# A change to a kernel

A Trainium2 kernel in Tile. Each change is traced through the code before it is run; then its result is given, and at the end why.

## The inputs

From the reference program:

~~~python
D_MODEL = 1024
BATCH = 1
SEQ = 1024
DEPTH = 1
GRID_W = 64
HEAD_DIM = 64
N_HEADS_DIL = 8
N_HEADS_NA = 8
WIDTH_DIL = N_HEADS_DIL * HEAD_DIM
WIDTH_NA = N_HEADS_NA * HEAD_DIM
DIL_PATTERNS = ((128, 1), (512, 4), (2048, 16))
QUERY_BLOCK = 64
NA_ROWS_MAX = 8
NA_COLS = 16
T5_BUCKETS = 32
T5_MAX_DISTANCE = 1024
D_FF = 2816
CONV_WIDTH = 3
RMS_EPS = 1e-6
IN_SPLITS = (WIDTH_DIL, WIDTH_DIL, WIDTH_DIL, WIDTH_NA, WIDTH_NA, WIDTH_NA, D_MODEL, D_MODEL)
IN_COLS = sum(IN_SPLITS)
kernel_name = "hybrid_dilated_neighbourhood_gated_encoder"
_drawn_inputs = setup_inputs
def setup_inputs(seed: int = 0) -> dict:
    key = jax.random.key(seed)
    ks = jax.random.split(key, 20)
    f32 = jnp.float32
    nrm = lambda k, shape, s: (jax.random.normal(k, shape, f32) * s)
    return {
        "x": nrm(ks[0], (BATCH, SEQ, D_MODEL), 1.0),
        "c": nrm(ks[1], (BATCH, D_MODEL), 1.0),
        "w_ada": nrm(ks[2], (DEPTH, D_MODEL, 6 * D_MODEL), D_MODEL ** -0.5),
        "b_ada": nrm(ks[3], (DEPTH, 6 * D_MODEL), 0.02),
        "g_mix": 1.0 + nrm(ks[4], (DEPTH, D_MODEL), 0.02),
        "w_in": nrm(ks[5], (DEPTH, D_MODEL, IN_COLS), D_MODEL ** -0.5),
        "rel_bias": nrm(ks[6], (T5_BUCKETS, N_HEADS_DIL), 0.5),
        "na_rpb": nrm(ks[7], (DEPTH, N_HEADS_NA, 2 * NA_ROWS_MAX - 1, 2 * NA_COLS - 1), 0.5),
        "w_branch_dil": nrm(ks[8], (DEPTH, WIDTH_DIL, D_MODEL), WIDTH_DIL ** -0.5),
        "w_branch_na": nrm(ks[9], (DEPTH, WIDTH_NA, D_MODEL), WIDTH_NA ** -0.5),
        "w_out": nrm(ks[10], (DEPTH, D_MODEL, D_MODEL), D_MODEL ** -0.5),
        "g_ffn": 1.0 + nrm(ks[11], (DEPTH, D_MODEL), 0.02),
        "w_up": nrm(ks[12], (DEPTH, D_MODEL, 2 * D_FF), D_MODEL ** -0.5),
        "conv_w": nrm(ks[13], (DEPTH, CONV_WIDTH, 2 * D_FF), CONV_WIDTH ** -0.5),
        "conv_b": nrm(ks[14], (DEPTH, 2 * D_FF), 0.01),
        "w_down": nrm(ks[15], (DEPTH, D_FF, D_MODEL), D_FF ** -0.5),
        "g_final": 1.0 + nrm(ks[16], (D_MODEL,), 0.02),
    }
def setup_inputs(seed=0):
    import zlib
    import numpy as np
    out = dict(_drawn_inputs(seed))
    spreads = {}
    factors = {'g_mix': 8.0, 'g_ffn': 4.053, 'conv_b': 21.502, 'g_final': 8.289}
    for name, (base, spread) in spreads.items():
        noise = np.random.default_rng([zlib.crc32(name.encode()), seed]).standard_normal(out[name].shape)
        drawn = base * np.exp(spread * noise) if base else spread * noise
        out[name] = __import__('jax').numpy.asarray(drawn.astype(out[name].dtype))
    for name, factor in factors.items():
        out[name] = (out[name] * factor).astype(out[name].dtype)
    return out
~~~

## The kernel

This version passes the check below. Parts that the changes do not touch are left out, as marked.

~~~python
import contextlib
import math
import itertools
import numpy as np
import concourse.bass as bass
from concourse import mybir
FT = mybir.dt.float32
FR = mybir.dt.float32r
AF = mybir.ActivationFunctionType
OP = mybir.AluOpType
PSUM = bass.MemoryType.PSUM
DRAM = bass.MemoryType.DRAM
S = 1024
D = 1024
KT = 8
FF = 22
EPS = 1e-6
NEG = -1e30
BIG = 3.0e38
G = 3
NA_T0 = (0, 2, 6, 10)
NA_NC = (6, 8, 8, 6)
def hybrid_encoder(tc, xT, c, w_ada, small, w_in, w_v, p1_bias, p23_bias, na_bias, ln2_mult, ident, w_br, w_out,
# ... lines 24 to 26 left out
    const = tc.alloc_tile_pool(name="const", bufs=1)
    wpool = tc.alloc_tile_pool(name="w", bufs=2)
    dram = tc.alloc_tile_pool(name="scr", bufs=1, space=DRAM)
    def f(ap):
        return ap.bitcast(FT)
    cpool = tc.alloc_tile_pool(name="consts", bufs=1, side="right")
    ada = cpool.tile([128, 120], FT, name="ada")[:, :48]
    cols = const.tile([128, 80], FT, name="cols")
    cs, ones, sig = cols[:, 0:8], cols[:, 8:9], cols[:, 16:24]
    am1, am2 = cols[:, 24:32], cols[:, 32:40]
    idt = const.tile([128, 128], FT, name="idt")
    sp.dma_start(idt, ident)
    sm = const.tile([128, 256], FT, name="sm")[:, :248]
# ... lines 40 to 43 left out
    def split(raw, hi, lo, lo_eng):
        act.activation(hi, raw, AF.Copy)
        lo_eng.tensor_tensor(lo, raw, f(hi), OP.subtract)
    def w_load(src):
        raw = wpool.tile([128, KT, 128], FT, name="wraw")
        sp.dma_start(raw, src)
        return raw
    def w_split(raw, lo_eng):
        hi = wpool.tile([128, KT, 128], FR, name="whi")
        lo = wpool.tile([128, KT, 128], FR, name="wlo")
        split(raw, hi, lo, lo_eng)
        return hi, lo
    def weights(src, lo_eng):
        return w_split(w_load(src), lo_eng)
    def product(psum, w, moving, k0=0, n=KT, ks=None):
        whi, wlo = w
        for k in ks or range(n):
            mhi, mlo = moving(k)
            pe.matmul(psum, whi[:, k0 + k], mhi, start=k == 0, stop=False)
            pe.matmul(psum, whi[:, k0 + k], mlo, start=False, stop=False)
            pe.matmul(psum, wlo[:, k0 + k], mhi, start=False, stop=k == n - 1)
    halves = [slice(0, 512), slice(512, 1024)]
    hpool = tc.alloc_tile_pool(name="h", bufs=1, side="right")
    h = {}
    def add_sums(pcol, sq, first, last, n=4):
        for t in range(n):
            pe.matmul(pcol[:, t:t + 1], sq[:, t * 128:(t + 1) * 128], ones, start=first and t == 0,
                      stop=last and t == n - 1, skip_group_check=True)
    def rstd_of(pcol, n):
        r = wpool.tile([128, 64], FT, name="rs", bufs=2)
        dve.tensor_scalar(r[:, :n], pcol[:, :n], 1.0 / D, EPS, OP.mult, OP.add)
        act.activation(r[:, :n], r[:, :n], AF.Sqrt)
        dve.reciprocal(r[:, :n], r[:, :n])
        return r
    def bcast(r, psum_pool, tag, n=4):
        pb = psum_pool.tile([128, 512], FT, name="pbc", tag=tag)
        for t in range(n):
            pe.transpose(pb[:, t * 128:(t + 1) * 128], r[:, t:t + 1].to_broadcast([128, 128]), idt)
        return pb
    def h_tile(dtype=FR):
        return hpool.tile([128, 512], dtype, name="h", bufs=32)
    xpool = tc.alloc_tile_pool(name="xs", bufs=4, side="right", reuse_waits="tile")
    def x_tile():
        return xpool.tile([128, S], FT, name="x")
    va_s = dram.tile([S, 512], FT, name="vas")
    va_b = dram.tile([9, 128, 512], FT, name="vab")
    vb_c = dram.tile([S, 512], FT, name="vbc")
    va_f = va_b.rearrange("j p n -> (j p) n")
    vb_s = [va_s[0:384], va_s[384:896], va_f[0:512], va_f[512:896]]
    g_scr = dram.tile([16, 128, S], FT, name="gs")
    o_scr = [dram.tile([4, 128, S], FT, name=n) for n in ("oa", "ob")]
    tpool = tc.alloc_tile_pool(name="tv", bufs=1, reuse_waits="tile")
    early = tc.alloc_tile_pool(name="early", bufs=1, reuse_waits="tile")
    ps = tc.alloc_tile_pool(name="ps0", bufs=1, space=PSUM, reuse_waits="tile")
    def t16(tag, dtype=FR):
        return tpool.tile([128, KT, 512], dtype, name=tag)
    def small_tile():
        return early.tile([128, 512], FT, name="mt", bufs=5)
    def bank(i):
        return ps.tile([128, 512], FT, name=f"b{i}")
    def ada_sums(parts, pa, start=True, stop=True):
        for i, (w, col) in enumerate(parts):
            n = w.shape[1] // 128
            for m in range(n):
                pe.matmul(pa[:, m:m + 1], w[:, m * 128:(m + 1) * 128], col, start=start and i + m == 0,
                          stop=stop and i == len(parts) - 1 and m == n - 1, skip_group_check=True)
        return pa
    def ada_rows(rows, n=KT):
        acc, out = (t[:, :rows[0].shape[1]] for t in (bank(6), small_tile()))
        last = min(n, KT - 1)
        for t in range(last + 1):
            dst = out if t == last else acc
            col = ones if t == n else cs[:, t:t + 1]
            if t == 0:
                dve.tensor_scalar(dst, rows[t], col, None, OP.mult)
            else:
                dve.scalar_tensor_tensor(dst, rows[t], col, acc, OP.mult, OP.add)
            yield out
    def ada_scaled(rows, n=0):
        for t in range(n, KT):
            act.activation(rows[t], rows[t], AF.Copy, scale=cs[:, t:t + 1])
            if t > n:
                pool.tensor_tensor(rows[n], rows[n], rows[t], OP.add)
            yield rows[n]
    def through(gen):
        for out in gen:
            pass
        return out
    def ada_load(j, tag):
        if tag:
            tile = t16(tag, FT)
            tiles = [tile[:, t:t + 2] for t in range(0, KT, 2)]
        else:
            tiles = [x_tile().rearrange("p (a b) -> p a b", a=2) for _ in range(4)]
        for i, t in enumerate(tiles):
            sp.dma_start(t, w_ada[j][:, 2 * i:2 * i + 2])
        return [t[:, i] for t in tiles for i in range(2)]
    def ada_halves():
        tile = t16("t0", FT).rearrange("p t n -> p (t n)")
        src = w_ada[0].rearrange("p t n -> p (t n)")
        for i in range(2):
            for t in range(2):
                cc = slice(2048 * i + 1024 * t, 2048 * i + 1024 * t + 1024)
                sp.dma_start(tile[:, cc], src[:, cc])
            yield [tile[:, 2048 * i + 256 * t:2048 * i + 256 * t + 256] for t in range(KT)]
    def ada_bias(j, pa):
        cc = slice(4 * j, 4 * j + 4)
        dve.tensor_tensor(ada[:, cc], pa[:, :4], b_ada[:, cc], OP.add)
    def ada_chunk(j, acc, b):
        ada_bias(j, ada_sums([(acc, ones)], bank(b)))
    def x_load(hf):
        x = []
        for kp in range(4):
            t = x_tile() if hf == 0 else wpool.tile([128, S], FT, name=("whi", "wlo")[kp % 2])
            sp.dma_start(t.rearrange("p (a b) -> p a b", a=2), xT[hf, kp])
            x += [t[:, 512 * i:512 * i + 512] for i in range(2)]
        return x
    def normed(x, k, pb):
        dve.tensor_tensor(x[k], x[k], pb, OP.mult)
    def modulated(x, hf, k):
        hi, lo = h[hf, k] = h_tile(), h_tile()
        t = bank(7)
        act.activation(t, x[k], AF.Identity, bias=ada[:, k:k + 1], scale=am1[:, k:k + 1])
        act.activation(hi, t, AF.Copy)
        return lambda: dve.tensor_tensor(lo, t, f(hi), OP.subtract)
    def warm(n):
        for _ in range(n):
            pe.matmul(idle, idt, idt, start=True, stop=True)
    def piece_bias(ks, pa):
        n = len(ks)
        ks = slice(ks[0], ks[-1] + 1)
        cc = [t[:, 0:16].rearrange("p (j k) -> p j k", j=2)[:, :, ks] for t in (ada, b_ada)]
        dve.tensor_tensor(cc[0], pa[:, :2 * n].rearrange("p (j i) -> p j i", j=2), cc[1], OP.add)
        dve.scalar_tensor_tensor(am1[:, ks], cc[0][:, 1], 1.0, g_mix[:, ks], OP.add, OP.mult)
    def raw_tile(br):
        return early.tile([128, 2, 512], FT, name="vraw", bufs=2) if br else \
            wpool.tile([128, 2, 512], FT, name="wraw")
    def v_load(br, kp):
        raw = raw_tile(br)
        sp.dma_start(raw, w_v[br, kp])
        return raw
    def v_split(raw, br, kp):
        for i in range(2):
            split(raw[:, i], vw[br][0][:, 2 * kp + i], vw[br][1][:, 2 * kp + i], pool)
    def v_products(br, hf, k, banks, ts=range(4)):
        hi, lo = vw[br]
        for t in ts:
            p = banks[t]
            hhi, hlo = (x[:, t * 128:t * 128 + 128] for x in h[hf, k])
            pe.matmul(p, hhi, hi[:, k], start=k == 0, stop=False, skip_group_check=True)
            pe.matmul(p, hlo, hi[:, k], start=False, stop=False, skip_group_check=True)
            pe.matmul(p, hhi, lo[:, k], start=False, stop=k == KT - 1, skip_group_check=True)
    def v_out(br, hf, banks):
        for t in list(banks)[::2]:
            vs = raw_tile(br)
            for i in range(2):
                act.activation(vs[:, i], banks[t + i], AF.Copy)
            r0 = hf * 512 + t * 128
            sp.dma_start((va_s, vb_c)[br][r0:r0 + 256].rearrange("(a p) n -> p a n", p=128), vs)
    def va_chunks(cc):
        v4 = va_s.rearrange("(r t) n -> r t n", r=4)[:, :, cc]
        for r in range(4):
            sp.dma_start(va_b[1:8, 32 * r:32 * r + 32, cc], v4[r, 16:240].rearrange("(j p) n -> j p n", p=32))
        for j, t0 in ((0, 0), (8, 240)):
            sp.dma_start(va_b[j, 0:64, cc].rearrange("(r p) n -> r p n", r=4), v4[:, t0:t0 + 16])
    act.activation(sig, cs, AF.Sigmoid)
    dve.tensor_tensor(cs, cs, sig, OP.mult)
    with tc.manual_schedule(engines={e.engine for e in (sp, act, dve, pool, pe)}):
        x = [x_load(0)]
        halves0 = ada_halves()
        pieces = [((0,), next(halves0))]
        sp.dma_start(sm, small)
        rows, raws = {}, [[v_load(br, 0) for br in range(2)]]
        pieces.append(((1,), next(halves0)))
        next(halves0, None)
        for j in range(1, 4):
            pieces.append(((2 * j, 2 * j + 1), ada_load(j, ("t0", "t1")[j % 2])))
# ... lines 221 to 242 left out
        for _ in range(3):
            next(summed)
        through(ada_scaled(pieces[0][1], 6))
        r = wpool.tile([128, 64], FT, name="rs", bufs=2)
        dve.tensor_scalar(r[:, :4], pcol[:, :4], 1.0 / D, EPS, OP.mult, OP.add)
        act.activation(r[:, :4], r[:, :4], AF.Sqrt)
        next(summed)
        dve.reciprocal(r[:, :4], r[:, :4])
        warm(2)
        pb = ps.tile([128, 512], FT, name="pbc", tag="b5")
        def broadcast():
            for t in range(4):
                pe.transpose(pb[:, t * 128:(t + 1) * 128], r[:, t:t + 1].to_broadcast([128, 128]), idt)
# ... lines 256 to 259 left out
        pbs = early.tile([128, 512], FT, name="pbs")
# ... lines 261 to 269 left out
        for p, (ks, _) in enumerate(pieces):
# ... lines 271 to 275 left out
            for k in ks:
                low = modulated(x[0], 0, k)
                for _ in range(2):
                    next(summed)
                low()
            if p == 0:
# ... lines 282 to 313 left out
        pb = ps.tile([128, 512], FT, name="pbc", tag="b2")
        scaled, summed = ada_scaled(rows[5]), ada_rows(rows[6])
        lows, qk_raw, ended = [], [], {}
        def second(k):
            if k < KT:
                normed(x[1], k, pb)
            if k > 1:
                lows.pop(0)()
                ended[6] = next(summed)
            if 0 < k <= KT:
                lows.append(modulated(x[1], 1, k - 1))
                ended[5] = next(scaled)
        broadcast()
        for k in range(KT):
# ... lines 328 to 372 left out
    qkpool = tc.alloc_tile_pool(name="qk", bufs=3, reuse_waits="tile")
    ps_g = tc.alloc_tile_pool(name="psg", bufs=2, space=PSUM, reuse_waits="tile")
    def qk_tiles(br, pr, ws=None):
        qt, kt = ((0, 4), (12, 16))[br]
        qs = [qkpool.tile([128, S], FR, name="qs") for _ in range(2)]
        ks = [qkpool.tile([128, S], FR, name="ks") for _ in range(2)]
        kl = [qkpool.tile([128, S], FR, name="kl") for _ in range(2)]
        qb = []
        def q_half(hf, w, p=None):
            cols = halves[hf]
            if p is None:
                p = ps_g.tile([128, 512], FT, name="pj")
# ... lines 385 to 388 left out
            for i in range(2):
# ... lines 390 to 394 left out
                act.activation(d[a], pp[a], AF.Copy)
                dve.tensor_tensor(d[b], pp[a], f(d[a]), OP.subtract)
        def q_windows(p, w, hf):
            whi, wlo = w
            for k in range(KT):
                mhi, mlo = (t.rearrange("p (r w c t) -> p r c w t", r=2, w=16, c=4) for t in h[hf, k])
                for x, (ww, m) in enumerate(((whi, mhi), (whi, mlo), (wlo, mhi))):
                    for r in range(2):
                        pe.matmul(p[:, 256 * r:256 * r + 256], ww[:, k], m[:, r], start=k + x + r == 0,
                                  stop=k == KT - 1 and x == 2, skip_group_check=True)
        def q_blocks():
            for i in range(2):
                q = qkpool.tile([128, S], FR, name="qb", bufs=2)
                for r in range(4):
                    pool.tensor_scalar(q.rearrange("p (b r j) -> p r b j", b=8, r=4)[:, r],
                                       f(qs[i][:, 256 * r:256 * r + 256]).rearrange("p (b j) -> p b j", b=8), 1.0, None,
                                       OP.mult)
                qb.append(q)
        def k_half(hf, w, p=None):
            cols = halves[hf]
            if p is None:
                p = ps_g.tile([128, 512], FT, name="pj")
                product(p, w, lambda k: h[hf, k])
            for i in range(2):
# ... lines 419 to 424 left out
                act.activation(kh[a], pp[a], AF.Copy, scale=0.125)
                dve.scalar_tensor_tensor(ll[a], pp[a], 0.125, f(kh[a]), OP.mult, OP.subtract)
        def k_copies():
            for i in range(2):
                a, b = slice(64 * i, 64 * i + 64), slice(64 - 64 * i, 128 - 64 * i)
                for t in (ks[i], kl[i]):
                    sp.dma_start(f(t[b]), f(t[a]))
# ... lines 432 to 448 left out
    def va_load(head, vr):
        cc = slice(64 * head, 64 * head + 64)
        sp.dma_start(vr[:, 0:8], va_s.rearrange("(t p) n -> p t n", p=128)[:, :, cc])
        sp.dma_start(vr[:, 8:15], va_b[1:8].rearrange("j p n -> p j n")[:, :, cc])
        for x_, j in ((0, 0), (64, 8)):
            sp.dma_start(vr[x_:x_ + 64, 15], va_b[j, 0:64, cc])
    def vb_load(head, vr):
        cc = slice(64 * head, 64 * head + 64)
        for cb in range(4):
            n = NA_NC[cb]
            sp.dma_start(vr[:16 * n, 4 * cb:4 * cb + 4], vb_s[cb].rearrange("(g p) n -> p g n", g=4)[:, :, cc])
    def v_tile(load, head, parts):
        vv = sm_pool.tile([128, 16, 128], FR, name="vv")
        lo = vv[:, :, 64:128]
        load(head, f(lo))
        for m, cs_ in parts:
            act.activation(vv[:m, cs_, 0:64], f(lo[:m, cs_]), AF.Copy)
            pool.tensor_tensor(lo[:m, cs_], f(lo[:m, cs_]), f(vv[:m, cs_, 0:64]), OP.subtract)
        return vv
    def vb_chunks(cc):
        for cb in range(4):
            t0, n = NA_T0[cb], NA_NC[cb]
            for r in range(4):
                sp.dma_start(vb_s[cb].rearrange("(w t r) n -> r w t n", r=4, t=n)[r, :, :, cc],
                             vb_c[256 * r:256 * r + 256, cc].rearrange("(w t) n -> w t n", t=16)[:, t0:t0 + n])
    ps_l = tc.alloc_tile_pool(name="psl", bufs=2, space=PSUM, reuse_waits="tile")
    ps_a = tc.alloc_tile_pool(name="psa", bufs=2, space=PSUM, reuse_waits="tile")
    sm_pool = tc.alloc_tile_pool(name="sm", bufs=2, reuse_waits="tile")
    lnm = sm_pool.tile([128, 384], FT, name="lnm", bufs=1)
    sp.dma_start(lnm, ln2_mult)
    def dil_inputs(head):
        bt = sm_pool.tile([128, 896], FT, name="bias", bufs=2)
        sp.dma_start(bt[:, 0:512], p1_bias[head])
        sp.dma_start(bt[:, 512:896], p23_bias[head])
        pool.tensor_tensor(bt[:, 512:896], bt[:, 512:896], lnm, OP.add)
        return bt, v_tile(va_load, head, ((128, slice(0, 16)),))
    early_inputs = [dil_inputs(head) for head in range(2)]
    qk = qk_tiles(0, 0, qk_w)
    def finish_o(po, dst):
        act.activation(dst, po[64:128], AF.Copy)
        dve.tensor_tensor(dst, po[0:64], dst, OP.add)
    def block_chunks(b):
        if b == 0:
            return (16, None), 256
        if b == 7:
            return (None, 208), 0
        return (32 * b - 16, 32 * b + 16), 128
    def attend_dil(pr, qk, work):
        qs, ks, kl, qb = qk
        u = [work.tile([128, S], FT, name=n) for n in ("u1", "u23")]
        st = sm_pool.tile([128, 2, 4, 8], FT, name="st")
        for i in range(2):
# ... lines 501 to 503 left out
            def window(t, t0, n=1):
                if t0 is None:
                    return t.rearrange("p (r x t) -> p x r t", r=4, x=16)[:, 0:16:15]
                return t.rearrange("p (r t) -> p r t", r=4)[:, :, t0:t0 + 32 * n].rearrange("p r (c t) -> p c r t", c=n)
            def softmax(d, bias, pp, mi, li):
                dve.tensor_tensor_reduce(pp, d, bias, -1.0, BIG, OP.add, OP.min, mi)
                act.activation(pp, pp, AF.Exp, bias=mi, scale=-1.0, accum_out=li)
            def split_t(pt):
                th, tl = work.tile([128, 512], FR, name="th", bufs=3), work.tile([128, 512], FR, name="tl", bufs=3)
                act.activation(th, pt, AF.Copy)
                dve.tensor_tensor(tl, pt, f(th), OP.subtract)
                return th, tl
            for r in range(4):
                s = ps_l.tile([128, 512], FT, name="S")
                P = sm_pool.tile([128, 2, 256], FT, name="P", bufs=5)
# ... lines 519 to 526 left out
                pt = ps_a.tile([128, 512], FT, name="T")
# ... lines 528 to 532 left out
                if r % 2 == 0:
                    po = ps_a.tile([128, 512], FT, name="O")
# ... lines 535 to 543 left out
            for n, bs in enumerate(((0, 7), (1, 2), (3, 4), (5, 6))):
                s = ps_l.tile([128, 512], FT, name="S")
                P = sm_pool.tile([128, 2, 256], FT, name="P", bufs=5)
# ... lines 547 to 558 left out
                for js in ([grp] if n < 3 else [(4, 5), (6, 7)]):
                    pt = ps_a.tile([128, 512], FT, name="T")
# ... lines 561 to 569 left out
                    for j in js:
# ... lines 571 to 573 left out
                        for part in parts:
                            z = part[0] // 4
                            fresh = po[z] is None
                            if fresh:
                                po[z] = ps_a.tile([128, 512], FT, name="O")
# ... lines 579 to 587 left out
        xs = work.tile([128, 2, 2, 8], FT, name="xs")
# ... lines 589 to 591 left out
        fa = work.tile([128, 2, 2, 8], FT, name="fa")
        fb = work.tile([128, 2, 2, 8], FT, name="fb")
        fl = work.tile([128, 2, 8], FT, name="fl")
        dve.tensor_tensor(fl, st[:, :, 0], xs[:, :, 0], OP.min)
        dve.tensor_tensor(fa[:, 0], fl, st[:, :, 0], OP.subtract)
        dve.tensor_tensor(fa[:, 1], fl, xs[:, :, 0], OP.subtract)
        act.activation(fa, fa, AF.Exp)
        dve.tensor_tensor(fb[:, 0], fa[:, 0], st[:, :, 1], OP.mult)
# ... lines 600 to 604 left out
        fx = work.tile([128, 2, 8], FT, name="fx")
# ... lines 606 to 608 left out
        for g, fac in ((0, fa[:, 0]), (1, fx)):
            for z in range(2):
                fw = sm_pool.tile([128, 4, 2, 64], FT, name="P", bufs=5)
                act.activation(fw, fac[:, :, 4 * z:4 * z + 4].rearrange("p i b -> p b i")
                               .rearrange("p b (i o) -> p b i o", o=1).to_broadcast([128, 4, 2, 64]), AF.Copy)
                pt = ps_a.tile([128, 512], FT, name="T")
# ... lines 615 to 623 left out
    def attend_na(pr, qk, work):
        qs, ks, kl, qb = qk
        oT = work.tile([128, S], FT, name="u1")
        for i in range(2):
# ... lines 628 to 630 left out
            st = work.tile([128, 2, 8], FT, name="stb")
# ... lines 632 to 634 left out
            for cb in range(4):
                t0, n = NA_T0[cb], NA_NC[cb]
                kn = 48 * n
                bt = sm_pool.tile([128, 896], FT, name="bias", bufs=2)
                sp.dma_start(bt[:, :2 * kn], na_bias[head][:, col:col + 2 * kn])
                P = sm_pool.tile([128, 2, 384], FT, name="P", bufs=5)
                for R in range(2):
                    s = ps_l.tile([128, 512], FT, name="S")
# ... lines 643 to 658 left out
            for pair in ((0, 3), (1, 2)):
# ... lines 660 to 663 left out
                for sp4 in spots:
                    pt = ps_a.tile([128, 512], FT, name="T")
                    for x_, (cb, g, R) in enumerate(sp4):
                        pe.transpose(pt[:m, 128 * x_:128 * x_ + 128], pn[cb][:, R, m * (g - R):m * (g - R) + m], idt)
                    th = work.tile([128, 512], FR, name="th", bufs=3)
                    tl = work.tile([128, 512], FR, name="tl", bufs=3)
                    act.activation(th[:m], pt[:m], AF.Copy)
                    dve.tensor_tensor(tl[:m], pt[:m], f(th[:m]), OP.subtract)
                    t3.append((th, tl))
                po = ps_a.tile([128, 512], FT, name="O")
                for y, cb in enumerate(pair):
                    jobs = ((1, t3[y], 128, 0, 256), (2, t3[2], 256 * y, 0, 256), (0, t3[y], 0, 0, 128),
                            (3, t3[y], 384, 128, 128))
                    for x_, (g, tt, c0, d0, n) in enumerate(jobs):
                        for t in tt:
                            pe.matmul(po[:, 256 * y + d0:256 * y + d0 + n], vv[:m, 4 * cb + g], t[:m, c0:c0 + n],
                                      start=x_ == 0 and t is tt[0], stop=x_ == 3 and t is tt[1],
                                      skip_group_check=True)
                for y, cb in enumerate(pair):
                    dst = oT[a].rearrange("p (r w t) -> p w r t", r=4, w=16)[:, :, :, 4 * cb:4 * cb + 4]
                    pv = po[:, 256 * y:256 * y + 256].rearrange("p (w r t) -> p w r t", w=16, r=4)
                    act.activation(dst, pv[64:128], AF.Copy)
                    dve.tensor_tensor(dst, pv[0:64], dst, OP.add)
        sp.dma_start(o_scr[1][pr], oT)
    def gate_tile(t):
        w = weights(w_in[24 + t], pool)
        for hf, cols in enumerate(halves):
            p = ps_g.tile([128, 512], FT, name="pj")
            product(p, w, lambda k: h[hf, k])
            g = gspool.tile([128, 512], FT, name="gs")
            act.activation(g, p, AF.Copy)
            sp.dma_start(g_scr[t][:, cols], g)
    gspool = tc.alloc_tile_pool(name="gs", bufs=2, side="right", reuse_waits="tile")
    with tc.tile_pool(name="at", bufs=2, reuse_waits="tile") as work:
        counts = (2, 2, 2, 2, 1, 1, 0, 6)
        for n in range(8):
            (attend_dil, attend_na)[n // 4](n % 4, qk, work)
            if n == 3:
                for hv in range(2):
                    vb_chunks(slice(hv * 256, hv * 256 + 256))
            if n < 7:
                qk = qk_tiles((n + 1) // 4, (n + 1) % 4)
                for t in range(sum(counts[:n]), sum(counts[:n + 1])):
                    gate_tile(t)
    for t in range(sum(counts[:7]), 16):
        gate_tile(t)
    sm_pool.release()
    ps_a.release()
    ps_l.release()
    qkpool.release()
    ps_g.release()
    gspool.release()
    hpool.release()
    ps = tc.alloc_tile_pool(name="ps", bufs=1, space=PSUM, reuse_waits="tile")
    mxpool = tc.alloc_tile_pool(name="mx", bufs=1, side="right", reuse_waits="tile")
    def half_tile(dtype=FT):
        return mxpool.tile([128, 512], dtype, name="x2", bufs=16)
    def load_x(src, hf, m):
        x = half_tile()
        sp.dma_start(x, src[m][:, halves[hf]])
        return x
    x2 = [[], []]
    mpool = tc.alloc_tile_pool(name="mg", bufs=1, side="right", reuse_waits="tile")
    ms = [mpool.tile([128, KT, S], FR, name=n) for n in ("mhi", "mlo")]
    def o_operands(br, tp):
        o = [tp.tile([128, 4, S], FR, name=f"o{br}{n}") for n in ("hi", "lo")]
        for hf in range(2):
            for pr in range(4):
                raw = opool.tile([128, 512], FT, name="oraw", bufs=4)
                sp.dma_start(raw, o_scr[br][pr][:, halves[hf]])
                split(raw, o[0][:, pr, halves[hf]], o[1][:, pr, halves[hf]], dve)
        return o
    opool = tc.alloc_tile_pool(name="o", bufs=1, reuse_waits="tile")
    o = [o_operands(0, opool)]
    sp_order = contextlib.ExitStack()
    with tc.tile_pool(name="gate", bufs=1, reuse_waits="tile") as work:
        sp_order.enter_context(tc.manual_schedule(engines={sp.engine}))
        w_raw = {m: w_load(w_br[m]) for m in range(2)}
        w_next = w_split(w_raw.pop(0), pool)
        o.append(o_operands(1, work))
        for m in range(KT):
            w = w_next
            w_raw[m + 2] = w_load(w_br[m + 2] if m + 2 < KT else w_out[m + 2 - KT])
            w_next = w_split(w_raw.pop(m + 1), pool)
            for hf in range(2):
                sg = []
                for br in range(2):
                    g = work.tile([128, 512], FT, name="g", bufs=8)
                    sp.dma_start(g, g_scr[8 * br + m][:, halves[hf]])
                    act.activation(g, g, AF.Sigmoid)
                    p = ps.tile([128, 512], FT, name="pj", bufs=6)
                    product(p, w, lambda k: [t[:, k, halves[hf]] for t in o[br]], 4 * br, 4)
                    dve.tensor_tensor(g, p, g, OP.mult)
                    sg.append(g)
                dve.tensor_tensor(sg[0], sg[0], sg[1], OP.add)
                split(sg[0], ms[0][:, m, halves[hf]], ms[1][:, m, halves[hf]], dve)
                x2[hf].append(half_tile())
                sp.dma_start(x2[hf][-1], xT[hf, m // 2][:, m % 2])
        sp_order.close()
    out_raw = [w_raw.pop(KT + 1)]
    opool.release()
    def operand(t, hi, lo, lo_eng):
        act.activation(hi, t, AF.Copy)
        lo_eng.tensor_tensor(lo, t, f(hi), OP.subtract)
    STEPS = (("11", "B11"), ("S2", "T2"), ("S1", "T1"), ("S3", "T3"), ("12", "B21"), ("S4", "B22"), ("22", "T4"))
    names = tuple(b for _, b in STEPS)
    def a_operands(raw, n, work, st, lo_eng=pool, last=False, ws=None, held=False):
        a11, a12, a21, a22 = raw[0][:, 0], raw[0][:, 1], raw[1][:, 0], raw[1][:, 1]
        ws = big([128, 2, n, 128]) if ws is None else ws
        S2, S1 = ws[:, 0], ws[:, 1]
        def pair(src, names, hi, lo, eng=pool):
            split(src, hi, lo, eng)
            for i, name in enumerate(names):
                st[name] = (hi[:, i], lo[:, i])
        def sums():
            pool.tensor_tensor(S1, a21, a22, OP.add)
            pool.tensor_tensor(S2, S1, a11, OP.subtract)
            pool.tensor_tensor(a21, a11, a21, OP.subtract)
        if not held:
            sums()
        hi, lo = (wpool.tile([128, KT, 128], FR, name=t).rearrange("p (a b) m -> p a b m", a=2)[:, :, :n]
                  for t in ("whi", "wlo"))
        pair(raw[0], ("11", "12"), hi, lo, lo_eng)
        yield
        if held:
            sums()
            yield
        hi, lo = (work(t).tile([128, 2, n, 128], FR, name=t, bufs=3) for t in ("wsh", "wsl"))
        pair(ws, ("S2", "S1"), hi, lo)
        if not held:
            dve.tensor_tensor(a12, a12, S2, OP.subtract)
        yield
        hi, lo = (work(t).tile([128, 2, n, 128], FR, name=t, bufs=3) for t in ("wsh", "wsl"))
        pair(raw[1], ("S3", "22"), hi, lo)
        yield
        if held:
            dve.tensor_tensor(a12, a12, S2, OP.subtract)
        s4 = work("wsl").tile([128, 2, n, 128], FR, name="wsl", bufs=3) if last else big([128, 2, n, 128], FR)
        pair(raw[0][:, 1:2], ("S4",), s4[:, 0:1], s4[:, 1:2])
        yield
    def products(st, n, moving, done, seq=range(7), in_psum=False):
        p, c = {}, {}
        def bank(x_):
            p[x_] = ps.tile([128, 512], FT, name="pj", bufs=6)
            return p[x_]
        def tmp(x_):
            c[x_] = wide()
            return c[x_]
        for j in seq:
            a, b = STEPS[j]
            x_ = "abcdacd"[j]
            psum = bank(x_) if j < 4 else p[x_]
            whi, wlo = st[a]
            for k in range(n):
                bhi, blo = moving(b, k)
                pe.matmul(psum, whi[:, k], bhi, start=j < 4 and k == 0, stop=False, skip_group_check=True)
                pe.matmul(psum, whi[:, k], blo, start=False, stop=False, skip_group_check=True)
                pe.matmul(psum, wlo[:, k], bhi, start=False, stop=k == n - 1, skip_group_check=True)
                if k == 1:
                    yield -1
            if j == 0:
                act.activation(tmp("t"), psum, AF.Copy)
            elif j == 1:
                dve.tensor_tensor(c["t"], psum, c["t"], OP.add)
            elif j == 2:
                dve.tensor_tensor(tmp("v"), psum, c["t"], OP.add)
            elif j == 3:
                dst = p["b"] if in_psum else c["v"]
                dve.tensor_tensor(dst, psum, c["v"], OP.add)
                done(1, 1, dst)
            elif j == 4:
                done(0, 0, psum)
            elif j == 5:
                dve.tensor_tensor(psum, psum, c["t"], OP.add)
                done(0, 1, psum)
            else:
                dst = psum if in_psum else c["t"]
                dve.tensor_tensor(dst, psum, c["t"], OP.add)
                done(1, 0, dst)
            yield j
    def reserve(tile_pool, tags):
        for name, size, bufs in tags:
            tile_pool.tile([128, size // 4], FT, name=name, bufs=bufs)
    keep = tc.alloc_tile_pool(name="keep", bufs=1, reuse_waits="tile")
    reserve(keep, (("wc", 2048, 5), ("big", 4096, 9)))
    def wide(dtype=FT):
        return keep.tile([128, 512], dtype, name="wc", bufs=5)
    def big(shape, dtype=FT):
        return keep.tile(shape, dtype, name="big", bufs=9)
    movs = {g0: {} for g0 in range(0, 9, G)}
    rest = (9, 10, 20, 21)
    stages = itertools.cycle(("pcol", "pbc"))
    def moved(n, k, src, then=None):
        if n in dops:
            hi, lo = (t[:, k] for t in dops[n])
        else:
            hi, lo = (work1[n].tile([128, 512], FR, name=n + e, bufs=G) for e in "hl")
        copy = ps.tile([128, 512], FT, name="stage", tag=next(stages))
        act.activation(copy, src, AF.Copy)
        act.activation(hi, src, AF.Copy)
        dve.tensor_tensor(lo, copy, f(hi), OP.subtract)
        if then:
            then(copy)
        return hi, lo
    def a_load(i):
        ra = big([128, S])
        sp.dma_start(ra, a_scr[i])
        return ra
    def b_operands(g0, mov):
        ra = [[a_load(i + 11 * j) for j in range(2)] for i in range(g0, g0 + G)]
        b = [(r[0][:, :512], r[0][:, 512:], r[1][:, :512], r[1][:, 512:]) for r in ra]
        yield
        t1 = [wide() for _ in range(G)]
        for k in range(G):
            b11, t2, b21, b22 = b[k]
            pool.tensor_tensor(t1[k], t2, b11, OP.subtract)
            pool.tensor_tensor(t2, b22, t1[k], OP.subtract)
        yield
        for n, src in (("B11", 0), ("T2", 1), ("T1", None), ("T3", 0), ("B21", 2), ("B22", 3), ("T4", 2)):
            if n in mov:
                continue
            mov[n] = []
            for k in range(G):
                b11, t2, b21, b22 = b[k]
                def then(copy):
                    if n == "T2":
                        dve.tensor_tensor(b11, copy, b11, OP.subtract)
                    if n == "B21":
                        dve.tensor_tensor(b21, copy, t2, OP.subtract)
                mov[n].append(moved(n, k, t1[k] if n == "T1" else b[k][src], then))
            yield
    def early_operand(k):
        lo = f(dops["B11"][1][:, k])
        sp.dma_start(lo, a_scr[k][:, :512])
        movs[0].setdefault("B11", []).append(moved("B11", k, lo))
    def end_operands(ends):
        ra = [a_load(i) for i in rest]
        yield
        yield
        spots = [(hf, i) for hf in range(2) for i in range(4)]
        for j in range(7):
            for x_, (hf, i) in enumerate(spots):
                if x_ // G == j:
                    ends[hf, i] = moved(names[j], x_ % G, ra[i][:, halves[hf]])
            yield
    def acc(m, hf, src):
        xx = x3[m, hf]
        dve.scalar_tensor_tensor(xx, src, ada[:, 40 + m:41 + m], xx, OP.mult, OP.add)
    jobs = [(g0, q) for g0 in range(0, 9, G) for q in range(4)]
    def down_load(g0, q):
        raw = []
        for i in range(2):
            r = wpool.tile([128, KT, 128], FT, name="wraw").rearrange("p (a b) m -> p a b m", a=2)[:, :, :G]
            sp.dma_start(r, w_down[q + 4 * i].rearrange("p (a b) m -> p a b m", a=2)[:, :, g0:g0 + G])
            raw.append(r)
        return raw
    oppools = [tc.alloc_tile_pool(name=n, bufs=1, reuse_waits="tile") for n in ("B11", "B21")]
    ops = {n: [p.tile([128, 4, 512], FR, name=n + e) for e in ("hi", "lo")] for n, p in zip(("B11", "B21"), oppools)}
    x_scr = dram.tile([KT, 128, S], FT, name="xs")
    a_scr = dram.tile([FF, 128, S], FT, name="as")
    shift2 = ada[:, 24:32]
    dshift = am1[:, :4]
    dve.tensor_tensor(dshift, shift2[:, 4:], shift2[:, :4], OP.subtract)
    def shifted(src, b, hi, lo):
        act.activation(hi, src, AF.Identity, bias=b)
        dve.scalar_tensor_tensor(lo, src, b, f(hi), OP.add, OP.subtract)
    def out_tile(hf, m, sqa, scaled):
        cols = halves[hf]
# ... lines 932 to 934 left out
        p = ps.tile([128, 512], FT, name="pj", bufs=6)
# ... lines 936 to 949 left out
    def up_load(t):
        raw = []
        for i in range(2):
            r = big([128, KT, 128]) if t in (0,) or t > 1 and t % 2 else wpool.tile([128, KT, 128], FT, name="wraw")
            sp.dma_start(r, w_up[up_order[t] + FF * i])
            raw.append(r.rearrange("p (a b) m -> p a b m", a=2))
        return raw
# ... lines 957 to 962 left out
    pcol = ps.tile([128, 512], FT, name="pcol")
    add_sums(pcol, sqa, True, False)
    add_sums(pcol, sq, False, True)
    bc = bcast(rstd_of(pcol, 4), ps, "pbc")
    for k in range(KT):
        dve.tensor_tensor(m1[k], m1[k], bc, OP.mult)
        hi, lo = ops[("B11", "B21")[k // 4]]
        shifted(m1[k], shift2[:, k:k + 1], hi[:, k % 4], lo[:, k % 4])
    m2 = []
    sqa = wide()
    for m in range(KT - 1):
        m2.append(half_tile())
        out_tile(1, m, sqa, m2[m])
        if m == 3:
            raw = {0: up_load(0)}
        if m > 3:
            pool.tensor_tensor(m2[m - 4], m2[m], m2[m - 4], OP.subtract)
    sts = [{} for _ in range(FF)]
    raw[1] = up_load(1)
    prep = [a_operands(raw.pop(t), 4, lambda t: work, sts[t], (dve, pool)[t], held=True) for t in range(2)]
    next(prep[0])
    next(prep[0])
    next(prep[1])
    late_mm, late_others = contextlib.ExitStack(), contextlib.ExitStack()
    late_mm.enter_context(tc.manual_schedule(engines={pe.engine}))
    late_others.enter_context(tc.manual_schedule(engines={act.engine, dve.engine, pool.engine}))
    m2.append(half_tile())
    sq = out_tile(1, KT - 1, sqa, m2[KT - 1])
    mpool.release()
    oppool2 = tc.alloc_tile_pool(name="ops2", bufs=1, side="right", reuse_waits="tile")
    for n in ("T2", "T1", "T3"):
        ops[n] = [oppool2.tile([128, 4, 512], FR, name=n + e) for e in ("hi", "lo")]
    oppool3 = tc.alloc_tile_pool(name="ops3", bufs=1, side="right", reuse_waits="tile")
    dops = {n: ops[n] for n in ("T2", "T1", "T3")}
    dops["B11"] = [oppool3.tile([128, G, 512], FR, name="B11" + e) for e in "hl"]
    first_ws = oppool3.tile([128, 2, G, 128], FT, name="ws")
    late = {n: [] for n in ("B22", "T4")}
    with tc.tile_pool(name="up", bufs=2, reuse_waits="tile") as work:
        def conv_in(y, t, hf, src):
            act.activation(y[:, halves[hf]], src, AF.Identity, bias=conv[:, 3, t:t + 1], scale=conv[:, 1, t:t + 1])
        def conv_taps(y, t, ph):
            w0, w2 = conv[:, 0, t:t + 1], conv[:, 2, t:t + 1]
            def tap(dst, src, wt):
                dve.scalar_tensor_tensor(y[:, dst], src, wt, y[:, dst], OP.mult, OP.add)
            tap(slice(256, 768), ph[0], w0)
            tap(slice(768, 1024), ph[1][:, 0:256], w0)
            tap(slice(1, 256), ph[1][:, 256:511], w0)
            tap(slice(0, 256), ph[0][:, 256:512], w2)
            tap(slice(256, 768), ph[1], w2)
            tap(slice(768, 1023), ph[0][:, 1:256], w2)
        def up_products(t, st, seq=range(7)):
            u, ys = [{}, {}], {i: big([128, S]) for i in range(2) if t == FF - 1}
            def done(i, hf, src):
                u[i][hf] = src
                if len(u[i]) == 1 and t < 2:
                    return
                with tc.high_priority(offset=-300 if t == FF - 1 else 0):
                    finish(i, hf)
            def finish(i, hf):
                if i not in ys:
                    ys[i] = big([128, S])
                for n in range(2) if t < 2 else (hf,):
                    conv_in(ys[i], up_order[t] + FF * i, n, u[i][n])
                if len(u[i]) == 2:
                    conv_taps(ys[i], up_order[t] + FF * i, u[i])
                if len(u[0]) + len(u[1]) == 4:
                    act.activation(ys[1], ys[1], AF.Gelu_apprx_tanh)
                    dve.tensor_tensor(ys[0], ys[0], ys[1], OP.mult)
                    sp.dma_start(a_scr[up_order[t]], ys[0])
            return products(st, 4, lambda n, k: late[n][k] if n in late else (ops[n][0][:, k], ops[n][1][:, k]), done,
                            seq, t > 1)
        gens = [up_products(t, sts[t], (0, 4, 1, 2, 3, 5, 6)) for t in range(2)]
        def advance(g):
            for j in g:
                if j >= 0:
                    return j
        t2 = {}
        def staged(k):
            return ps.tile([128, 512], FT, name="stage", tag="pcol") if k == 1 else \
                ps.tile([128, 512], FT, name="pj", bufs=6)
        def copied(k):
            t2[k] = staged(k)
            act.activation(t2[k], m1[k], AF.Copy)
        def t2_sum(k):
            dve.tensor_tensor(m2[k], m2[k], bc, OP.mult)
            dve.tensor_tensor(t2[k], t2[k], m2[k], OP.add)
            act.activation(ops["T2"][0][:, k], t2[k], AF.Identity, bias=shift2[:, 4 + k:5 + k])
            act.activation(m1[k], t2[k], AF.Copy)
        def t2_low(k):
            dve.scalar_tensor_tensor(ops["T2"][1][:, k], t2[k], shift2[:, 4 + k:5 + k], f(ops["T2"][0][:, k]), OP.add,
                                     OP.subtract)
        def t1_sum(k):
            dve.tensor_tensor(m2[4 + k], m2[4 + k], bc, OP.mult)
            dve.tensor_tensor(t2[k], m2[4 + k], t2[k], OP.subtract)
            act.activation(ops["T1"][0][:, k], t2[k], AF.Copy)
        def t1_low(k):
            dve.tensor_tensor(ops["T1"][1][:, k], t2[k], f(ops["T1"][0][:, k]), OP.subtract)
        copied(0)
        next(prep[0])
        pool.tensor_tensor(m2[3], m2[7], m2[3], OP.subtract)
        pcol = ps.tile([128, 512], FT, name="pcol")
        add_sums(pcol, sqa, True, False)
        next(gens[0])
        add_sums(pcol, sq, False, True)
        r = rstd_of(pcol, 4)
        copied(1)
        advance(gens[0])
        bc = bcast(r, ps, "pbc")
        copied(2)
        t2_sum(0)
        next(prep[1])
        next(prep[1])
        advance(gens[1])
        t2_sum(1)
        t2_low(0)
        advance(gens[0])
        t2_sum(2)
        t2_low(1)
        advance(gens[1])
        t1_sum(0)
        t2_low(2)
        t1_low(0)
        copied(3)
        t2_sum(3)
        next(prep[0])
        t1_sum(1)
        t2_low(3)
        t1_low(1)
        t1_sum(2)
        t1_sum(3)
        t1_low(2)
        t1_low(3)
        for k in range(4):
            pool.tensor_tensor(m1[4 + k], m1[4 + k], m1[k], OP.subtract)
        for k in range(4):
            shifted(m2[k], dshift[:, k:k + 1], ops["T3"][0][:, k], ops["T3"][1][:, k])
        next(prep[0])
        for k in range(4):
            late["B22"].append((half_tile(FR), half_tile(FR)))
            shifted(m2[4 + k], shift2[:, 4 + k:5 + k], *late["B22"][k])
        for k in range(4):
            late["T4"].append((half_tile(FR), half_tile(FR)))
            operand(m1[4 + k], *late["T4"][k], pool)
        next(prep[1])
        next(prep[1])
        late_others.close()
        for _ in range(3):
            for g in gens:
                advance(g)
        late_mm.close()
        for t in range(FF):
            nxt = iter(())
            if t + 2 < FF:
                raw[t + 2] = up_load(t + 2)
            if 0 < t < FF - 1:
                nxt = a_operands(raw.pop(t + 1), 4, lambda t: work, sts[t + 1], last=t + 2 == FF)
                next(nxt)
            for j in gens[t] if t < 2 else up_products(t, sts[t]):
                for _ in range((0, 0, 0, 0, 0, 2, 1)[j] if t == 1 else j in (1, 2, 5)):
                    next(nxt, None)
                if t == FF - 2 and j == 4:
                    early_operand(0)
                if t == FF - 2 and j == 6:
                    early_operand(1)
                if t == FF - 1 and j == 0:
                    early_operand(2)
                    more = b_operands(0, movs[0])
                    next(more)
                    next(more)
                if t == FF - 1 and j in (1, 2, 3):
                    next(more)
    for p in oppools[::-1]:
        p.release()
    x3 = {}
    def x3_load(q):
        for m, hf in ((q + 4, 1), (q, 0), (q, 1), (q + 4, 0)):
            x3[m, hf] = load_x(x_scr, hf, m)
    work1 = {n: tc.alloc_tile_pool(name=n, bufs=1, reuse_waits="tile") for n in ("wsh", "wsl", "B21", "B22", "T4")}
    for n in ("wsh", "wsl"):
        reserve(work1[n], ((n, 3072, 3),))
    for n in ("B21", "B22", "T4"):
        reserve(work1[n], [(n + e, 2048, G) for e in "hl"])
    ends = {}
    sts = [{} for _ in jobs]
    first = a_operands(down_load(*jobs[0]), G, work1.get, sts[0], ws=first_ws)
    sp_order = contextlib.ExitStack()
    sp_order.enter_context(tc.manual_schedule(engines={sp.engine}))
    x3_load(0)
    for _ in range(4):
        with tc.high_priority(offset=500):
            next(first)
        next(more, None)
    for n, (g0, q) in enumerate(jobs):
        nxt = iter(())
        if n + 1 < len(jobs):
            nxt = a_operands(down_load(*jobs[n + 1]), G, work1.get, sts[n + 1])
        if n < 3:
            x3_load(n + 1)
        if n == 2:
            sp_order.close()
        if q == 2:
            more = b_operands(g0 + G, movs[g0 + G]) if g0 + G < 9 else end_operands(ends)
        for j in products(sts[n], G, lambda b, k: movs[g0][b][k], lambda i, hf, src: acc(q + 4 * i, hf, src),
                          in_psum=True):
            if j in (0, 1, 2, 5):
                next(nxt, None)
            if q == 2 and j in (0, 3) or q == 3 and j >= 0:
                next(more)
    def end_weights(m):
        raw = wpool.tile([128, KT, 128], FT, name="wraw")
        sp.dma_start(raw[:, :4].rearrange("p (a b) m -> p a b m", a=2),
                     w_down[m].rearrange("p (a b) m -> p a b m", a=2)[:, :, 9:11])
        w = big([128, 2, 4, 128], FR)
        split(raw[:, :4], w[:, 0], w[:, 1], dve)
        return w[:, 0], w[:, 1]
    def end_norm(hf, cs, bc, m):
        xx = x3[m, hf][:, cs]
        dve.scalar_tensor_tensor(xx, xx, g_fin[:, m:m + 1], bc, OP.mult, OP.mult)
        sp.dma_start(out[m][:, halves[hf]][:, cs], xx)
    end_w = {m: end_weights(m) for m in range(2)}
    before = None
    with tc.manual_schedule(engines={dve.engine}):
        for hf, cs in ((0, slice(0, 512)), (1, slice(0, 256)), (1, slice(256, 512))):
            n = cs.stop - cs.start
            late = []
            for m in range(KT):
                if hf == 0 and m + 2 < KT:
                    end_w[m + 2] = end_weights(m + 2)
                p = ps.tile([128, 512], FT, name="pj", bufs=6)[:, :n]
                product(p, end_w[m], lambda i: [t[:, cs] for t in ends[hf, i]], n=4)
                xx = x3[m, hf][:, cs]
                dve.scalar_tensor_tensor(xx, p, ada[:, 40 + m:41 + m], xx, OP.mult, OP.add)
                if before and m >= 1:
                    end_norm(*before, m - 1)
                sq = wide()[:, :n]
                act.activation(sq, xx, AF.Square)
                if m == 0:
                    sqa = sq
                elif m < 6:
                    pool.tensor_tensor(sqa, sqa, sq, OP.add)
                else:
                    late.append(sq)
            if before:
                for m in range(KT - 1, KT):
                    end_norm(*before, m)
            pcol = ps.tile([128, 512], FT, name="pcol")
            late.insert(0, sqa)
            for i, sq in enumerate(late):
                add_sums(pcol, sq, i == 0, i == len(late) - 1, n // 128)
            before = hf, cs, bcast(rstd_of(pcol, n // 128), ps, "pbc", n // 128)[:, :n]
        hf, cs, bc = before
        y = {m: wide().rearrange("p (t s) -> p t s", t=2) for m in range(0, KT, 2)}
        for m in range(KT):
            yy, xx = y[m // 2 * 2][:, m % 2], x3[m, hf][:, cs]
            if m < 8:
                dve.scalar_tensor_tensor(yy, xx, g_fin[:, m:m + 1], bc, OP.mult, OP.mult)
            else:
                act.activation(xx, xx, AF.Copy, scale=g_fin[:, m:m + 1])
                pool.tensor_tensor(yy, xx, bc, OP.mult)
        for m in (0,2,4,6):
            (act if m == 2 else sp).dma_start(out[m:m + 2, :, halves[hf]][:, :, cs].rearrange("t p s -> p t s"), y[m])
    for p in (oppool3, oppool2, mxpool, *list(work1.values())[::-1], keep, ps, dram, wpool, cpool, const):
        p.release()
_POS = np.array([4 * t + r for r in range(4) for t in range(256)])
def _bucket(rel):
    n, exact = 16, 8
    a = np.abs(rel)
    af = np.maximum(a, 1).astype(np.float32)
    large = exact + (np.log(af / np.float32(exact)) / np.float32(math.log(1024 / exact))
                     * np.float32(n - exact)).astype(np.int32)
    large = np.minimum(large, n - 1)
    return np.where(rel > 0, n, 0) + np.where(a < exact, a, large)
def _p1_index():
    p = np.arange(128)[:, None]
    def window(u0, u1):
        r, u = np.divmod(np.arange(4 * (u1 - u0)), u1 - u0)
        rel = 4 * (u0 + u - 16 - p % 32) + r - p // 32
        return np.where(np.abs(rel) <= 64, _bucket(rel), 32)
    none = np.full((128, 64), 32)
    return np.concatenate([none, window(32, 48), window(0, 32), window(32, 64), window(16, 32), none], axis=1)
def _p23_index():
    p, u = np.arange(128)[:, None], np.arange(384)[None, :]
    dt = u - 128 - p
    near, far = np.abs(dt) <= 64, dt % 4 == 0
    return np.where(near | far, _bucket(4 * dt), 32), np.where(near & far, math.log(2.0), 0.0).astype(np.float32)
# ... lines 1248 to 1261 left out
def _rows(w):
    k, n = w.shape[0] // 128, w.shape[1] // 128
    return w.reshape(k, 128, n, 128).transpose(2, 1, 0, 3)
def _cols(v):
    return v.reshape(-1, 128).T
# ... lines 1267 to 1295 left out
def kernel(**inputs):
# ... lines 1297 to 1302 left out
    args = {k: nc.dram_tensor(k, v.shape, mybir.dt.from_np(v.dtype), kind="ExternalInput").ap()
            for k, v in arrays.items()}
    out = nc.dram_tensor("out", (KT, 128, S), FT, kind="ExternalOutput").ap()
# ... lines 1306 to 1313 left out
~~~

## The check

Each version is built for the chip and then run in the instruction-level simulator with its race detector on. The run must end, and the outputs must be finite and agree with the reference within bounds. A version can fail by a data race, a semaphore race, a deadlock, NaN or inf, wrong values, a read of memory that it has not written, or a refusal by the build. The simulator fills memory that was never written with NaN and refuses most reads of bytes that still belong to an earlier tile. Tile gives a tile its slot at its first write; tiles of one tag take their slots in the order in which the code first writes them, while other ready work may be reordered; a deadlock over slots is found when the kernel is built.

## Change 1, to the kernel above

~~~diff
--- before.py
+++ after.py
@@ -797,7 +797,8 @@
         pair(raw[1], ("S3", "22"), hi, lo)
         yield
         if held:
-            dve.tensor_tensor(a12, a12, S2, OP.subtract)
+            pool.tensor_tensor(a12, a12, S2, OP.subtract)
+            yield
         s4 = work("wsl").tile([128, 2, n, 128], FR, name="wsl", bufs=3) if last else big([128, 2, n, 128], FR)
         pair(raw[0][:, 1:2], ("S4",), s4[:, 0:1], s4[:, 1:2])
         yield
@@ -1085,6 +1086,7 @@
         copied(3)
         t2_sum(3)
         next(prep[0])
+        next(prep[1])
         t1_sum(1)
         t2_low(3)
         t1_low(1)
@@ -1094,17 +1096,18 @@
         t1_low(3)
         for k in range(4):
             pool.tensor_tensor(m1[4 + k], m1[4 + k], m1[k], OP.subtract)
+        for p in prep:
+            next(p)
         for k in range(4):
             shifted(m2[k], dshift[:, k:k + 1], ops["T3"][0][:, k], ops["T3"][1][:, k])
-        next(prep[0])
+        for p in prep:
+            next(p)
         for k in range(4):
             late["B22"].append((half_tile(FR), half_tile(FR)))
             shifted(m2[4 + k], shift2[:, 4 + k:5 + k], *late["B22"][k])
         for k in range(4):
             late["T4"].append((half_tile(FR), half_tile(FR)))
             operand(m1[4 + k], *late["T4"][k], pool)
-        next(prep[1])
-        next(prep[1])
         late_others.close()
         for _ in range(3):
             for g in gens:
~~~

### Trace

1. The diff in order.
   - `a_operands`, held path: the `a12 - S2` subtract moves from dve to pool, and a `yield` follows it. It touches `raw[0][:, 1]` and `ws[:, 0]`, both SBUF.
   - After `t2_sum(3)`: a new `next(prep[1])` follows `next(prep[0])`.
   - After the `m1[4 + k]` subtracts: both generators advance once.
   - After the four T3 `shifted` calls: both advance again in place of prep[0] alone.
   - The two trailing `next(prep[1])` are removed. Tags touched are `wsh`, `wsl` (bufs=3), `big` (bufs=9) and `wraw` (bufs=2).

2. Do the yields and calls still match? The held generator now yields six times: (1) split of raw[0], (2) sums, (3) split of ws, (4) split of raw[1], (5) pool subtract, (6) S4. prep[0] is called 2 early, then 1, 1, 1, 1, which is six. prep[1] is called 1 early, then 2, 1, 1, 1, also six. No StopIteration occurs, and `st["S4"]` is set for both. The non-held path keeps four yields, since the new one is inside `if held`. Counts close.

3. Is the moved subtract legal and ordered? The Trainium skill bars GpSimd from PSUM only; `raw` comes from `big` or `wraw`, and `ws` from `big`, all SBUF. `pair(raw[0], ...)` reads a12 in phase 1, before phase 5 overwrites it. S2 is written by pool in `sums()` at phase 2. The skill says that consecutive Pool instructions do not order different Q7 cores, but here Tile adds the wait between the two. S4's split, in phase 6, reads a12 through a tile dependency. This closes.

4. What does phase 4 of prep[1] now need? It runs `hi, lo = (work(t).tile([128, 2, n, 128], FR, name=t, bufs=3) for t in ("wsh", "wsl"))`. First writes of `wsh` in code order:
   - prep[0] phase 3 (after `copied(0)`): first slot, S2/S1 of t=0.
   - prep[1] phase 3 (after `t2_sum(0)`): second slot, S2/S1 of t=1.
   - prep[0] phase 4 (after `t2_sum(3)`): third slot, S3/22 of t=0.
   - prep[1] phase 4: fourth tile, and only three slots exist.

   So the fourth needs one of the three released.

5. When is any of them released? `gens` run in the order (0, 4, 1, 2, 3, 5, 6). Step j=1 is S2 with T2, j=2 is S1 with T1, j=3 is S3 with T3.
   - The first slot has S2 in `hi[:, 0]` and S1 in `hi[:, 1]`, so it is held until j=2 of gens[0], which reads `ops["T1"]` for k = 0 to 3.
   - The second slot is the same for gens[1], again needing T1.
   - The third slot holds S3 and 22, needing T3 and T4.

   Before the loop of three advances, the PE has been given only j=0 and j=4 of each generator. Those use "11" and "12" from `whi`/`wlo`, so they release no `wsh`.

6. Who produces T1? `t1_sum(k)` writes `act.activation(ops["T1"][0][:, k], t2[k], AF.Copy)`. `t1_sum(0)` precedes the new call, while `t1_sum(1)`, `t1_sum(2)`, `t1_sum(3)` follow it. T3's high parts, also on act, come later still.

7. May act step over the waiting write? Phase 4 begins with `act.activation(hi, raw, AF.Copy)` in `split`, the first write of the fourth `wsh`. `late_others.enter_context(tc.manual_schedule(engines={act.engine, dve.engine, pool.engine}))` is still open; `late_others.close()` comes afterwards. Act therefore keeps code order, and the skill gives ScalarE a strict FIFO queue. The cycle is: act's fourth `wsh` write waits for a release; the release waits for gens[0] j=2 on PE; that matmul waits for T1 with k=1; T1 k=1 waits on act behind the blocked write.

8. Did the old placement have the same cycle? There prep[1] phase 4 stood after all T1, T3, B22 and T4 writes on act. PE could run j=1 and j=2 of gens[0] from completed operands, and the first slot came free. The old order closes where the new one does not.

9. Remaining places: the later phases 5 and 6 of both generators allocate only `big` for S4 and lie behind the blocked write. `m1[4 + k]` subtracts on pool are unchanged in content. They add no earlier fault.

10. Weighing: counts, engine legality and data order hold, but the fourth `wsh` tile cannot get a slot under any schedule that respects act's pinned order. The forecast is a slot deadlock, expected while the kernel is built.

Verdict before the run: it deadlocks (chance of passing: 3 in 100).

### Result

The version deadlocked.

~~~text
DeadlockException: Deadlock detected!
Tile wraw_8697 (needed by I-8698, InstDMACopy from kernel.py::955) is waiting for a slot of tag 'wraw' (without tag= or offset=, a tile's tag is its name) of pool 'w' (bufs=2); all of that tag's slots are held by wraw_8350, wraw_8352.
Tile wsh_8540 (needed by I-8542, InstActivation from kernel.py::45) is waiting for a slot of tag 'wsh' (without tag= or offset=, a tile's tag is its name) of pool 'up' (bufs=3); all of that tag's slots are held by wsh_8423, wsh_8472, wsh_8536.
If the tiles on a line above must be live at the same time, raise bufs= for their tag or give some of them another tag.
  line 1309, in kernel: with tile.TileContext(nc, schedule_with_timeline_sim=True) as tc:
~~~

## Trying a fix

Steps 4 to 7 already found this fault. `wsh_8540` is the fourth `wsh` tile, written through `split` (line 45) by the added `next(prep[1])` before `t1_sum(1)`; `wsh_8423`, `wsh_8472` and `wsh_8536` are the three before it. `wraw_8697` only queues behind the t=1 weights `wraw_8350` and `wraw_8352`.

~~~diff
--- before.py
+++ after.py
@@ -1087,5 +1087,4 @@
         t2_sum(3)
         next(prep[0])
-        next(prep[1])
         t1_sum(1)
         t2_low(3)
@@ -1095,4 +1094,5 @@
         t1_low(2)
         t1_low(3)
+        next(prep[1])
         for k in range(4):
             pool.tensor_tensor(m1[4 + k], m1[4 + k], m1[k], OP.subtract)
~~~

All T2 and T1 parts now precede the fourth `wsh` write, so the PE can run step 1 of both generators and step 2 of `gens[0]`, freeing the first slot. Six `pj` banks suffice: `g0` and `g1` hold two, and the banks of `t2` free at `t1_low`. Both generators still advance six times. The risk is that T3, B22 and T4 now queue behind the waiting write, but step 2 reads none of them. Chance of passing: 86 in 100.

The patched version passed the check.

The run confirms that all of T1 written before the fourth `wsh` tile is enough for the build and the simulator; the patched version was not run on a chip. The patch cures the fault and gives up only that early advance. The forecast's "`g0` and `g1`" means `gens[0]` and `gens[1]`; `t2[1]` holds a `pcol` bank, not a `pj` one. That the `wraw` holders are t=1's weights is likely, as `out_tile` is partly left out.

## Why change 1 failed

The rule that decides the case comes from the message and the code: a tile's first write waits for a free slot of its tag, and pinned work on the same engine waits behind it. With the tag's slots all held, and `bufs=`, the tags and the pinning left as they are, the write must therefore stand after every write pinned on its own engine that the releasing matmul, or a matmul pinned ahead of it, waits for. Before the change, prep[1]'s two trailing calls stood after the T1 writes, so that rule was kept.

On a chip. The build stops while the instructions are being ordered, so no program exists and nothing reaches a chip.

The trace in hindsight. The forecast was right. Steps 4 to 7 decided it, and the message bears them out by tag, count of holders and activation. Step 8's account of the old order holds as well. The patched version shows that standing behind T1 is enough: T3, B22 and T4 may follow the fourth `wsh` write. It keeps the subtract on pool, and so bears out step 3's finding for the build and the simulator, and step 2's count: both generators still get six calls. The trace did not foresee the secondary `wraw` wait.

To carry over. When a change moves a generator's advance earlier inside a manually ordered region, count the live tiles of each tag at the new point. For the tile that exceeds `bufs`, check that whatever the pinned engine itself must write for the releasing matmul and for the matmuls pinned ahead of it, such as the high parts of T1 for k = 0 to 3 here, stands before that tile's first write.
